# A change to a kernel

A Trainium2 kernel in Tile. Each change is traced through the code before it is run; then its result is given, and at the end why.

## The inputs

From the reference program:

~~~python
D_MODEL = 1024
BATCH = 1
SEQ = 256
DEPTH = 1
HEAD_DIM = 64
ATTN_HEADS = 8
ATTN_WIDTH = ATTN_HEADS * HEAD_DIM
ROPE_DIM = HEAD_DIM // 4
ROPE_THETA = 500000.0
DILATED_PATTERNS = ((128, 1), (512, 4), (2048, 16))
HG_HEADS = 4
HG_EXPAND = 128
HG_VDIM = 128
HG_KDIM = HG_HEADS * HG_EXPAND
HG_WIDTH = HG_HEADS * HG_VDIM
HG_CHUNK = 64
MIX_WIDTH = ATTN_WIDTH + HG_WIDTH
IN_SIZES = (ATTN_WIDTH, ATTN_WIDTH, ATTN_WIDTH, HG_KDIM, HG_KDIM, HG_WIDTH, HG_WIDTH)
IN_COLS = sum(IN_SIZES)
D_FF = 2816
EPS = 1e-6
NEG_INF = -1e30
DEPTH_2 = 2
CHUNK = 64
D_A = D_MODEL // 2
S5_H = 16
S5_G = D_A // S5_H
S5_P = 64
DT_MIN = 1e-3
DT_MAX = 1e-1
D_B = D_MODEL - D_A
POOL_WINDOWS = (2, 4, 8, 16)
POOL_GROUPS = len(POOL_WINDOWS)
POOL_C = D_B // POOL_GROUPS
SB_HEADS = 16
SB_HEAD_DIM = D_MODEL // SB_HEADS
SB_BLOCK = 128
N_EXPERTS = 16
N_EXPERT_GROUPS = 4
EXPERTS_PER_GROUP = N_EXPERTS // N_EXPERT_GROUPS
TOP_K = 2
D_EXPERT = 512
PLE_DIM = 256
LN_EPS = 1e-5
F32 = jnp.float32
def setup_inputs(seed=0):
    out = dict(first_inputs(seed))
    for name, value in second_inputs(seed + 1).items():
        if name != "x":
            out[name + "_2"] = value
    return out
def setup_inputs(seed=0):
    import zlib
    import numpy as np
    out = dict(_drawn_inputs(seed))
    spreads = {}
    factors = {'q_norm': 3.985,
     'k_norm': 4.227,
     's5_lambda_re_2': 64.0,
     's5_b_re_2': 3.438,
     'ffn2_norm': 3.438,
     's5_b_im_2': 6.584,
     's5_c_re_2': 2.778,
     's5_c_im_2': 3.234,
     'ln_ffn_g_2': 2.814,
     'ln_ffn_b_2': 2.954}
    for name, (base, spread) in spreads.items():
        noise = np.random.default_rng([zlib.crc32(name.encode()), seed]).standard_normal(out[name].shape)
        drawn = base * np.exp(spread * noise) if base else spread * noise
        out[name] = jnp.asarray(drawn.astype(out[name].dtype))
    for name, factor in factors.items():
        out[name] = (out[name] * factor).astype(out[name].dtype)
    return out
~~~

## The kernel

This version passes the check below. Parts that the changes do not touch are left out, as marked.

~~~python
from contextlib import ExitStack
import concourse.bass as bass
import concourse.tile as tile
from concourse import mybir
from concourse._compat import with_exitstack
F32 = mybir.dt.float32
F32R = mybir.dt.float32r
BF = mybir.dt.bfloat16
I32 = mybir.dt.int32
AF = mybir.ActivationFunctionType
OP = mybir.AluOpType
AX = mybir.AxisListType
P = 128
D = 1024
T = 256
DFF = 2816
NE = 16
DE = 512
CAP = 64
ALPHA = 4.0 ** 0.25
NEG = -1e30
C_ROPE, C_POOL, C_IOTA = 0, 32, 96
O_UNEG, O_LT, O_HG, O_LOW, O_CNT = 0, 128, 256, 384, 400
NCST, NONCE = 160, 784
V_HGO, V_PSC, V_LB0, V_LB1, V_D, V_LRE, V_LIM, V_LDT = 0, 1, 5, 9, 13, 17, 33, 49
V_G = 65
NVEC = 153
G_FFN1, G_MIX, G_FFN2 = 8, 9, 10
RING, RING3, H3 = 11, 13, 6
SPLIT = 832
PLE = (0, 0, 0, 2, 5, 8)
S5 = ("U0 U0 O0 U1 O0 O1 U1 O1 O2 V0 O2 V0 W0 W1 O3 V1 O3 V1 W2 W3 Y0 Y0 Y1 Y1 p0 p1 Y2 Y2 P4 Y3 Y3 G0 G1 "
      "P5 G2 G3 p2 p3 P6 L0 L1 L2 L3 P7 P0 P1")
MIX = ("q0 q0 q0 q0 q0 q1 q1 q1 q1 q1 A0 A1 A0 v0 A0 A1 v0 v0 v0 h0 A1 A0 h0 A0 h0 A1 A1 h0 f0 f0 A2 f0 "
       "f0 A2 d0 i0 A3 A2 A3 i0 A2 A2 A3 A3 A3 i0 i0 r0 g0 r0 r0 r0 g0 r0 g0 r0 g0 r0 P0 g0 P1 g0 P2 P3 "
       "P4 P5")
STICK = ("V0 V0 V0 V0 Q0 Q0 Q0 Q0 A0 Q1 Q1 A0 A1 Q1 A0 Q1 A1 A0 A1 A2 Q2 Q2 A1 A2 Q2 A3 A3 A2 Q2 A3 A2 A3 "
         "A4 V1 A5 V1 A4 V1 A4 V1 A5 A4 Q3 Q3 A5 Q3 Q3 A6 A5 P0 A7 P1 A6 P2 A6 P3 A7 A6 P4 A7 A7 P5")
@with_exitstack
def transformer_kernel(ctx: ExitStack, tc: tile.TileContext, A, out, stop=None):
    nc = tc.nc
    PE, V, S, G = nc.tensor, nc.vector, nc.scalar, nc.gpsimd
    cpool = ctx.enter_context(tc.tile_pool(name="cst", bufs=1))
    hpool = ctx.enter_context(tc.tile_pool(name="h", bufs=8))
    rpool = ctx.enter_context(tc.tile_pool(name="r", bufs=RING))
    xpool = ctx.enter_context(tc.tile_pool(name="x", bufs=4))
    qpool = ctx.enter_context(tc.tile_pool(name="q", bufs=9))
    mpool = ctx.enter_context(tc.tile_pool(name="m", bufs=1))
    spool = ctx.enter_context(tc.tile_pool(name="s", bufs=7))
    psum = ctx.enter_context(tc.tile_pool(name="ps", bufs=4, space=bass.MemoryType.PSUM))
    pacc = ctx.enter_context(tc.tile_pool(name="pa", bufs=4, space=bass.MemoryType.PSUM))
    def tl(pool, tag, cols, shape, dt, name, bufs=None):
# ... lines 53 to 56 left out
        t = pool.tile([P, cols], dt, tag=tag, name=name, bufs=bufs)
# ... lines 58 to 65 left out
    cur = {}
    def H(shape, dt=F32, name="h"):
        return tl(hpool, "h", 1024, shape, dt, name)
    def M(shape, dt=F32, name="m", wide=None):
        if wide is None and cur["both"]:
            cur["m_n"] = (cur.get("m_n", -1) + 1) % (H3 + RING3)
            wide = cur["m_n"] >= H3
        if wide:
            return tl(mpool, "r3", 1024, shape, dt, name, RING3)
        return tl(mpool, "m", 1024, shape, dt, name, H3)
    cur["both"] = True
    def X(shape, dt=F32, name="x"):
        return tl(xpool, "x", 1024, shape, dt, name)
    def XH(shape, dt=F32, name="xh"):
        return tl(xpool, "xh", 1024, shape, dt, name)
    def Q(shape, dt=F32, name="q"):
        return tl(qpool, "q", 512, shape, dt, name)
    def SM(shape, dt=F32, name="s"):
        return tl(spool, "s", 64, shape, dt, name)
    def PT(shape, name="pt"):
        return tl(psum, "t", 512, shape, F32, name)
    def PA(shape, name="pa"):
        return tl(pacc, "a", 512, shape, F32, name)
    LEAD_FIRST = [G,V,V,G]
    LEAD_MIX, LEAD_FFN, LEAD_S5, LEAD_STICK = [G, V, V, V], [G, V, V, V], [G, G, G, G], [G,G]
    LEND = [X, XH] * 4 + [H] * 4
    def fb(ap):
        return ap.bitcast(F32)
    first = XH([P], name="first")
    vec = cpool.tile([P, NVEC], F32, name="vec")
    cst = cpool.tile([P, NCST], F32, name="cst")
# ... lines 97 to 110 left out
    cm05 = cpool.tile([P, 4], F32, name="cm05")
    G.memset(cm05, -0.5)
    qkn = cpool.tile([P, 144], F32, name="qkn")
    hgm = cpool.tile([P, P], mybir.dt.uint8, name="hgm")
    low = cpool.tile([P, 16], mybir.dt.uint8, name="low")
    identr = cpool.tile([P, P], F32R, name="identr")
    ident = fb(identr)
    G.tensor_copy(identr, first)
    mone = cpool.tile([P, 1], F32R, name="mone")
    uneg = cpool.tile([P, P], F32R, name="uneg")
    oneb = cpool.tile([P, 1], BF, name="oneb")
    ltb = cpool.tile([P, P], BF, name="ltb")
    rw = cpool.tile([P, 8, NE], F32, name="rw")
    def late_constants():
        once = M([O_CNT], name="once")
        for i in (G.dma_start(once, A["once"][:, :O_CNT]), G.dma_start(cst, A["cst"]), G.dma_start(qkn, A["qkn"].to_broadcast([P, 144])),
                  G.dma_start(rw, A["router_w"])):
            after(i, cur["g"])
        G.tensor_copy(hgm, once[:, O_HG:O_HG + P])
        G.tensor_copy(low, once[:, O_LOW:O_LOW + 16])
        G.tensor_copy(uneg, once[:, O_UNEG:O_UNEG + P])
        G.memset(once[:, :1], -1.0)
        G.tensor_copy(mone, once[:, :1])
        G.memset(oneb, 1.0)
        G.tensor_copy(ltb, once[:, O_LT:O_LT + P])
    specs = []
    def rows(ap, r0, nr, c0, ncol):
        return ap[r0:r0 + nr * P, c0:c0 + ncol].rearrange("(k p) f -> p k f", p=P)
    def ffn_specs(n):
        w1, w3, w2 = A[n + "_w1"], A[n + "_w3"], A[n + "_w2"]
        for g in range(12):
            if g < 11:
                for w in (w1, w3):
                    for k in range(2):
                        specs.append(rows(w, k * 512, 4, g * 256, 256))
            if g > 0:
                for k in range(2):
                    specs.append(rows(w2, (g - 1) * 256 + k * P, 1, 0, 1024))
    def nat_specs(w, c0):
        for k in range(4):
            specs.append(rows(w, k * 256, 2, c0, 512))
    def tr_specs(w, c0):
        for k in range(2):
            specs.append(rows(w, k * 512, 4, c0, 256))
    def out_specs(w, nk=8):
        for k in range(nk):
            specs.append(rows(w, k * P, 1, 0, 1024))
# ... lines 158 to 176 left out
    def moe_specs(i):
        gate = [rows(A["ple_gate"][i], k * P, 1, 0, 1024) for k in range(8)]
        def up(w, p):
            for k in range(4):
                for e in (2 * p, 2 * p + 1):
                    specs.append(rows(A[w][i, e], k * 256, 2, 0, 512))
# ... lines 183 to 207 left out
    class Stream:
        def __init__(self):
            self.n, self.pos, self.tiles, self.loads = 0, 0, [], []
            self.ring, self.third, self.lent = 0, None, {}
        def slot(self, shape, name):
            if self.n in self.lent:
                return self.lent[self.n](shape, F32, name)
            self.ring += 1
            if self.third is not None and (self.ring - self.third - 1) % (RING + RING3) < RING3:
                return tl(mpool, "r3", 1024, shape, F32, name, RING3)
            return tl(rpool, "r", 1024, shape, F32, name)
        def depth(self):
            return RING + sum(n >= self.pos for n in self.lent) + (0 if self.third is None else RING3)
        def ahead(self, n):
            while self.n < min(len(specs), self.pos + n):
                ap = specs[self.n]
                t = self.slot([ap.shape[1], ap.shape[2]], f"w{self.n}")
                self.loads.append(nc.sync.dma_start(t, ap))
                self.tiles.append(t)
                self.n += 1
        def widen(self):
            self.third = self.ring
            cur["both"] = False
        def lend(self, slots, skip=0):
            self.lent.update((self.n + skip + i, slot) for i, slot in enumerate(slots))
            self.ahead(self.depth() - 1)
        def next(self):
            self.pos += 1
            self.ahead(1 if self.n < self.pos else 0)
            t = self.tiles[self.pos - 1]
            self.ahead(self.depth() - 1)
            return t
    W = Stream()
    def wsplit(eng=V):
        t = W.next()
        sh = list(t.shape[1:])
        hi, lo = XH(sh, F32R, "whi"), X(sh, F32R, "wlo")
        a = S.activation(hi, t, AF.Copy)
        if cur.get("lead_act"):
            behind = cur["lead_act"].pop(0)
            if behind:
                after(a, behind)
        if cur.get("lead"):
            eng = cur["lead"].pop(0)
            i = eng.tensor_tensor(lo, t, fb(hi), op=OP.subtract)
            if eng is V:
                after(i, cur["hold"])
            if eng is G:
                if "pow" in cur:
                    after(i, cur["pow"])
                cur["g"] = i
            return hi, lo
        i = eng.tensor_tensor(lo, t, fb(hi), op=OP.subtract)
        if eng is V and "hold" in cur:
            after(i, cur["hold"])
        return hi, lo
    def after(i, j):
        tc.add_manual_dep(i.ins, j.ins.name, mybir.DependencyInfo(
            mybir.DependencyClass.NoSync, mybir.DependencyReason.DATA), reason="order")
    def tables(name):
        i = S.preload_act_table_set(name)
        if "act" in cur:
            after(i, cur["act"])
    def split_to(hi, lo, src, scale=1.0):
        cur["act"] = S.activation(hi, src, AF.Copy if isinstance(scale, float) else AF.Identity, scale=scale)
        if isinstance(scale, float) and scale == 1.0:
            return V.tensor_tensor(lo, src, fb(hi), op=OP.subtract)
        return V.scalar_tensor_tensor(lo, src, scale, fb(hi), op0=OP.mult, op1=OP.subtract)
    def mm3(o, lh, ll, rh, rl, start, stop):
        PE.matmul(o, lh, rh, start=start, stop=False)
        PE.matmul(o, lh, rl, start=False, stop=False)
        PE.matmul(o, ll, rh, start=False, stop=stop)
    def mm(o, l, r, start=True, stop=True, **kw):
        PE.matmul(o, l, r, start=start, stop=stop, **kw)
    def rpow(o, i, eps):
        n = i.shape[-1]
        t = SM([n], name="rp")
        V.tensor_scalar(t, i, eps, None, op0=OP.add)
        cur["pow"] = G.tensor_tensor(o, t, cm05[:, :n], op=OP.pow)
    def rpow_wide(o, i, eps):
        x, t = SM([i.shape[-1]], name="rx"), SM([i.shape[-1]], name="rt")
        V.tensor_scalar(x, i, eps, None, op0=OP.add)
        S.activation(o, x, AF.Ln)
        S.activation(o, o, AF.Exp, scale=-0.5)
        V.tensor_tensor(t, o, o, op=OP.mult)
        V.scalar_tensor_tensor(t, t, -0.5, x, op0=OP.mult, op1=OP.mult)
        V.scalar_tensor_tensor(o, t, 1.5, o, op0=OP.add, op1=OP.mult)
    def transposed(src, name="xT"):
        hi = [H([4, T], F32R, name + "h") for _ in range(2)]
        lo = [H([4, T], F32R, name + "l") for _ in range(2)]
        for i in range(2):
            for kk in range(2):
                p = PT([4, P], name=name + "p")
                s = src[i][kk] if isinstance(src[i], list) else src[i][:, kk * 512:(kk + 1) * 512]
                for k in range(4):
                    PE.transpose(p[:, k, :], s[:, k * P:(k + 1) * P], ident)
                tk = slice(i * P, (i + 1) * P)
                cur["lo"] = split_to(hi[kk][:, :, tk], lo[kk][:, :, tk], p)
        return ([hi[k // 4][:, k % 4, :] for k in range(8)], [lo[k // 4][:, k % 4, :] for k in range(8)])
    def gains(row, n, behind=None):
        cur["gains"] = [H([D], name="gain") for _ in range(n)]
        for r in range(n):
            i = (nc.sync if behind else G).dma_start(cur["gains"][r], A["ln"][row + r:row + r + 1, :].to_broadcast([P, D]))
            if behind:
                after(i, behind)
    def rms_T(x, before=None):
        w = cur["gains"] if len(cur["gains"]) == 2 else [cur["gains"][0][:, j * 512:(j + 1) * 512] for j in range(2)]
        xn = [[Q([512], name="xn") for _ in range(2)] for _ in range(2)]
        for i in range(2):
# ... lines 317 to 333 left out
        xh, xl = rms_T(x, before)
# ... lines 335 to 340 left out
        acc = [[PA([512], name="yacc") for _ in range(2)] for _ in range(2)]
        def second(*groups):
            ws = [(g, hh, hl, k) + wsplit() for g, hh, hl in groups for k in range(2)]
            for i in range(2):
                c = slice(i * P, (i + 1) * P)
                order = [(w, j) for w in ws for j in range(2)]
                for (g, hh, hl, k, wh, wl), j in order:
                        d = slice(j * 512, (j + 1) * 512)
                        mm3(acc[i][j], hh[:, k, c], hl[:, k, c], wh[:, 0, d], wl[:, 0, d],
                            g == 0 and k == 0, g == 10 and k == 1)
# ... lines 351 to 374 left out
        def finish(i):
            for j in range(2):
                c = slice(j * 512, (j + 1) * 512)
                V.scalar_tensor_tensor(x[i][:, c], acc[i][j], 0.5, x[i][:, c], op0=OP.mult, op1=OP.add)
        return finish
    def natural_units(xh, xl):
        ps = [PA([512], name="nat") for _ in range(2)]
        for kk in range(4):
            wh, wl = wsplit()
            for k2 in range(2):
                k = kk * 2 + k2
                for i in range(2):
                    c = slice(i * P, (i + 1) * P)
                    mm3(ps[i], xh[k][:, c], xl[k][:, c], wh[:, k2, :], wl[:, k2, :], k == 0, k == 7)
            if kk < 3:
                yield
        return ps
    def transp_units(xh, xl):
        ws = [wsplit() for _ in range(2)]
        p = PA([2, T], name="tr")
        for sub in range(2):
            c = slice(sub * P, (sub + 1) * P)
            for k in range(8):
                wh, wl = ws[k // 4]
                mm3(p[:, sub, :], wh[:, k % 4, c], wl[:, k % 4, c], xh[k], xl[k], k == 0, k == 7)
            if sub == 0:
                yield
        return p
    def run(program, parts):
        gens = {}
        for n in program.split():
            if n not in gens:
                gens[n] = parts[n[0]](int(n[1]))
            next(gens[n], None)
        for n, g in gens.items():
            for _ in g:
                assert False, n
    def whole(units):
        try:
            while True:
                next(units)
        except StopIteration as e:
            return e.value
    def natural(xh, xl):
        return whole(natural_units(xh, xl))
    def transp(xh, xl):
        return whole(transp_units(xh, xl))
    class Project:
        def __init__(self, n=8):
            self.acc = [[PA([512], name="oacc") for _ in range(2)] for _ in range(2)]
            self.k, self.n = 0, n
        def add(self, *chunks):
            ws = [wsplit() for _ in chunks]
            for i in range(2):
                order = [(n, j) for n in range(len(chunks)) for j in range(2)]
                for n, j in order:
                        mh, ml = chunks[n]
                        c = slice(j * 512, (j + 1) * 512)
                        k = self.k + n
                        mm3(self.acc[i][j], mh[:, i * P:(i + 1) * P], ml[:, i * P:(i + 1) * P],
                            ws[n][0][:, 0, c], ws[n][1][:, 0, c], k == 0, k == self.n - 1)
            self.k += len(chunks)
        def finish(self, x, scale):
            def f(i):
                for j in range(2):
                    c = slice(j * 512, (j + 1) * 512)
                    V.scalar_tensor_tensor(x[i][:, c], x[i][:, c], scale, self.acc[i][j], op0=OP.mult, op1=OP.add)
                return x[i][:, :512], x[i][:, 512:]
            return f
    def project_out(chunks, x, scale, last=3):
        pr = Project(len(chunks))
        for c in chunks[:-last]:
            pr.add(c)
        pr.add(*chunks[-last:])
        return pr.finish(x, scale)
    def mixer(x, before):
        xh, xl = rms_T(x, before)
# ... lines 452 to 456 left out
        chunks = [(mh[k // 4][:, k % 4, :], ml[k // 4][:, k % 4, :]) for k in range(8)]
# ... lines 458 to 506 left out
        hi = M([2, 512], name="hi")
        def values(d):
            def f(c):
                ps = yield from natural_units(xh, xl)
                for i in range(2):
                    S.copy(d[:, i, :], ps[i])
            return f
# ... lines 514 to 561 left out
        def queries(_):
            for g in range(2):
                p = yield from transp_units(xh, xl)
                S.copy(hq[:, 2 * g:2 * g + 2, :], p)
                if g == 0:
                    yield
        def gates(_):
            for g in range(2):
                p = yield from transp_units(xh, xl)
                cur["act"] = S.activation(a[:, 2 * g:2 * g + 2, :], p, AF.Sigmoid)
                if g == 0:
                    yield
# ... lines 574 to 661 left out
        def project(k):
            if not pj:
                pj.append(Project())
            pj[0].add(*(chunks[j] for j in ((k,) if k < 5 else (5, 6, 7))))
            yield
# ... lines 667 to 669 left out
    def cmul(orr, oi, ar, ai, br, bi, tmp, eng=None):
        e = eng or V
        e.tensor_tensor(tmp[0], ar, br, op=OP.mult)
        e.tensor_tensor(tmp[1], ai, bi, op=OP.mult)
        e.tensor_tensor(orr, tmp[0], tmp[1], op=OP.subtract)
        e.tensor_tensor(tmp[0], ar, bi, op=OP.mult)
        e.tensor_tensor(tmp[1], ai, br, op=OP.mult)
        return e.tensor_tensor(oi, tmp[0], tmp[1], op=OP.add)
    def s5_prep(pr):
        z = M([28, 16], name="s5z", wide=True)
        lre, lim = vec[:, V_LRE:V_LRE + 16], vec[:, V_LIM:V_LIM + 16]
        dt, mag, ang, sn, cs, half = (z[:, n, :] for n in range(6))
# ... lines 682 to 687 left out
        def bcast(q):
            return q[:, :, None].to_broadcast([P, 16, 32])
# ... lines 690 to 722 left out
        def powers():
            cmul(*pw[1], lbr, lbi, lbr, lbi, t, G)
            cmul(*pw[2], *pw[1], lbr, lbi, t, G)
            cmul(*pw[3], *pw[1], *pw[1], t, G)
            G.tensor_tensor(r4, mag, mag, op=OP.mult)
            G.tensor_tensor(r4, r4, r4, op=OP.mult)
            cmul(*un[0], cs, sn, cs, sn, t, G)
            cmul(*un[1], *un[0], *un[0], t, G)
# ... lines 731 to 743 left out
                        G.tensor_copy(pr["ws"][o][:, ri, :, 3 - n, :], cur_[ri][:, 4 * o:4 * o + 4, :])
# ... lines 745 to 771 left out
        def outputs():
            pr["cy"] = [M([2, 16, 32], name="cy", wide=n < 2) for n in range(4)]
            c = pr["bc"][1]
            for n in range(4):
                tmp = M([2, 16, 32], name="ctmp", wide=True)
                tmp = [tmp[:, 0], tmp[:, 1]]
                cy = pr["cy"][n]
                cmul(cy[:, 0], cy[:, 1], c[:, 0], c[:, 1], bcast(pw[n][0]), bcast(pw[n][1]), tmp, G)
                V.tensor_scalar(cy[:, 1], cy[:, 1], -1.0, None, op0=OP.mult)
        def tables():
            E = pr["E"] = [M([16, 64], name="er", wide=True), M([16, 64], name="ei", wide=True)]
# ... lines 783 to 801 left out
    def s5_pool(x, pr, before):
        for i in range(2):
            before(i)
        xh, xl = transposed(x)
# ... lines 806 to 873 left out
        def inputs(c):
            p = yield from transp_units(xh, xl)
            S.copy(us[:, c], p)
            uT.append(us[:, c])
        def pool_inputs(c):
            p = yield from transp_units(xh, xl)
            vT.append(Q([2, T], name="vT"))
            S.copy(vT[c], p)
        mh = [H([4, T], F32R, "mh") for _ in range(2)]
        ml = [H([4, T], F32R, "ml") for _ in range(2)]
        yh, yl = [H([4, T], F32R, n) for n in ("yh", "yl")]
        def pool(g):
            p = PT([T], name="pool")
            mm(p, pw[:, g, :], pooled[g])
            split_to(mh[1][:, g, :], ml[1][:, g, :], p, vec[:, V_PSC + g:V_PSC + g + 1])
            yield
        def gelu(o):
            y = yg[o // 2][:, o % 2, :]
            S.activation(y, y, AF.Gelu_apprx_tanh)
            split_to(yh[:, o, :], yl[:, o, :], y)
            yield
# ... lines 895 to 909 left out
        def project(n):
            if not po:
                po.append(Project())
            po[0].add(*((mh[k // 4][:, (k % 4), :], ml[k // 4][:, (k % 4), :]) for k in ((n,) if n != 1 else (1, 2, 3))))
            yield
        run(S5, {"U": inputs, "V": pool_inputs, "O": octet, "W": windows, "Y": output, "p": pool, "G": gelu, "L": glu,
                 "P": project})
        return po[0].finish(x, ALPHA)
    def ln_stats(halves, eps):
        st = SM([2, 6], name="bst")
        mv = SM([2], name="bmv")
        r = SM([2], name="brs")
        for j in range(2):
            cur["bn"] = V.bn_stats(st[:, j, :], halves[j])
        V.bn_aggr(mv, st.rearrange("p a b -> p (a b)"))
        rpow(r[:, 0:1], mv[:, 1:2], eps)
        cur["hold"] = V.scalar_tensor_tensor(r[:, 1:2], mv[:, 0:1], -1.0, r[:, 0:1], op0=OP.mult, op1=OP.mult)
        return r[:, 0:1], r[:, 1:2], mv[:, 0:1]
    def column(row, k):
        return vec[:, V_G + 8 * row + k:V_G + 8 * row + k + 1]
    def layer_norm_T(x, before, row, eps, then=None):
        qs, hi, lo = [[], []], [], []
        def allocate():
            hi.extend(H([4, T], F32R, "xTh") for _ in range(2))
            lo.extend(H([4, T], F32R, "xTl") for _ in range(2))
        def split(i):
            tk = slice(i * P, (i + 1) * P)
            for kk in range(2):
                split_to(hi[kk][:, :, tk], lo[kk][:, :, tk], qs[i][kk])
        def chunks():
            return ([hi[k // 4][:, k % 4, :] for k in range(8)], [lo[k // 4][:, k % 4, :] for k in range(8)])
        def later():
            allocate()
            split(0)
            split(1)
            return chunks()
        if not then:
            allocate()
        for i in range(2):
            halves = before(i)
            r, m, _ = ln_stats(halves, eps)
            cur["z"] = S.activation(x[i][:, :512], halves[0], AF.Identity, scale=r, bias=m)
            cur["zv"] = V.tensor_scalar(x[i][:, 512:], halves[1], r, m, op0=OP.mult, op1=OP.add)
        for i in range(2):
            if then:
                then(-1 - i, qs)
            for kk in range(2):
                p = PT([4, P], name="xTp")
                for k in range(4):
                    cur["xTp"] = PE.transpose(p[:, k, :], x[i][:, (4 * kk + k) * P:(4 * kk + k + 1) * P], ident)
                q = Q([4, P], name="xTq")
                qs[i].append(q)
                for k in range(4):
                    g, b = column(row, 4 * kk + k), column(row + 1, 4 * kk + k)
                    if kk and not (then and i == 0):
                        a = V.tensor_scalar(q[:, k, :], p[:, k, :], g, b, op0=OP.mult, op1=OP.add)
                        if not then:
                            cur["hold"] = a
                    else:
                        cur["q"] = S.activation(q[:, k, :], p[:, k, :], AF.Identity, scale=g, bias=b)
            if then:
                then(i, qs)
            else:
                split(i)
        if then:
            then(2, qs)
            return later
        return chunks()
    def layer_norm_out(before, eps):
        g, b = cur["gains"]
# ... lines 980 to 982 left out
        for i in range(2):
# ... lines 984 to 993 left out
            nc.sync.dma_start(out[i * P:(i + 1) * P, SPLIT:], o[i][:, SPLIT:])
    def onehot(rk, q):
        oh = Q([2, 4 * CAP], F32R, "oh")
        iota = cst[:, C_IOTA:C_IOTA + CAP][:, None, :].to_broadcast([P, 4, CAP])
        for t in range(2):
            V.tensor_tensor(oh[:, t, :].rearrange("p (e s) -> p e s", s=CAP), iota,
                            rk[:, t, 4 * q:4 * q + 4, None].to_broadcast([P, 4, CAP]), op=OP.is_equal)
        return oh
    def router(p, parts):
# ... lines 1003 to 1012 left out
        def better(v, n):
            ge, gt = Q([n, 4, 4], name="ge"), Q([n, 4, 4], name="gt")
            a, b = v[:, :, None, :].to_broadcast([P, n, 4, 4]), v[:, :, :, None].to_broadcast([P, n, 4, 4])
            V.tensor_tensor(ge, a, b, op=OP.is_ge)
            V.tensor_tensor(gt, a, b, op=OP.is_gt)
            V.copy_predicated(ge.rearrange("p n a b -> p n (a b)"), low[:, None, :].to_broadcast([P, n, 16]),
                              gt.rearrange("p n a b -> p n (a b)"))
            c = SM([n, 4], name="better")
            V.tensor_reduce(c.rearrange("p n a -> p (n a)"), ge.rearrange("p n a b -> p (n a) b"), axis=AX.X, op=OP.add)
            return c
# ... lines 1023 to 1026 left out
        V.tensor_scalar(one, one, 0.5, None, op0=OP.is_lt)
        ob = spool.tile([P, 2, NE], BF, tag="ob", name="ob", bufs=2)
# ... lines 1029 to 1032 left out
        mm(pk[:, 0, :], ltb, ob[:, 0, :])
        mm(pk[:, 1, :], oneb.to_broadcast([P, P]), ob[:, 0, :], stop=False)
        mm(pk[:, 1, :], ltb, ob[:, 1, :], start=False)
        mm(pk[:, 2, :], oneb.to_broadcast([P, P]), ob[:, 0, :], stop=False)
        cur["rank"] = PE.matmul(pk[:, 2, :], oneb.to_broadcast([P, P]), ob[:, 1, :], start=False, stop=True)
        parts.pop(0)("score", "rank")
        rk = SM([2, NE], name="rank")
        big = SM([2, NE], name="big")
        V.tensor_scalar(big, ob, 1.0, -1000.0, op0=OP.subtract, op1=OP.mult)
        V.tensor_tensor(rk, big, pk[:, 0:2, :], op=OP.add)
        oh = [onehot(rk, 0)]
        cn = SM([1], name="cn")
        V.tensor_reduce(cn, pk[:, 2, :], axis=AX.X, op=OP.max)
        ci = spool.tile([P, 1], I32, tag="ci", name="ci", bufs=2)
        V.tensor_copy(ci, cn)
        V.tensor_tensor(sc, sc, ob, op=OP.mult)
        ws = SM([2], name="wsum")
        V.tensor_reduce(ws, sc, axis=AX.X, op=OP.add)
        V.reciprocal(ws, ws)
        V.tensor_tensor(sc, sc, ws[:, :, None].to_broadcast([P, 2, NE]), op=OP.mult)
        late = SM([2, NE], name="late")
        V.tensor_scalar(late, rk, float(CAP), None, op0=OP.is_ge)
        V.scalar_tensor_tensor(late, late, 1.0 / ALPHA, sc, op0=OP.mult, op1=OP.mult)
        return oh, rk, sc, late, ci
    def slots_T(oh, sc, p):
        t_ = PT([T + NE], name="ohTp")
        for t in range(2):
            PE.transpose(t_[:, t * P:(t + 1) * P], fb(oh[p // 2])[:, t, p % 2 * P:(p % 2 + 1) * P], ident)
        for t in range(2):
            mm(t_[:, T:], fb(oh[p // 2])[:, t, p % 2 * P:(p % 2 + 1) * P], sc[:, t, :],
               start=t == 0, stop=t == 1)
        o, g = Q([T], F32R, "ohT"), SM([1], name="sgate")
        S.copy(o, t_[:, :T])
        for h in range(2):
            r, e = slice(h * 64, (h + 1) * 64), T + 2 * p + h
            V.tensor_scalar(g[r, :], t_[r, e:e + 1], 1.0 / ALPHA, None, op0=OP.mult)
        return o, g
    def ple_projection(i, pro):
        pt = Q([2, T], name="pT")
        S.dma_start(pt, A["pT"][:, i])
        pj = [W.next() for _ in range(2)]
        def part(t, j):
            def f(act, pe=None):
                c = slice(j * 512, (j + 1) * 512)
                p = PA([512], name="pro")
                for k in range(2):
                    a = PE.matmul(p, pt[:, k, t * P:(t + 1) * P], pj[k][:, 0, c], start=k == 0, stop=k == 1)
                    if pe:
                        after(a, cur[pe])
                a = S.activation(pro[t][:, c], p, AF.Copy, scale=1.0 / ALPHA)
                after(a, cur[act])
            return f
        return [part(t, j) for t in range(2) for j in range(2)]
    def moe_layer(i, x, before, row, eps, next_gains):
        pro = [M([D], name="pro") for _ in range(2)]
        nh = [M([D], F32R, "nh") for _ in range(2)]
        nl = [M([D], F32R, "nl") for _ in range(2)]
        parts = ple_projection(i, pro)
        xg = {}
        def gather(q, oh):
            xs = [H([4, T], name="xg") for _ in range(2)]
            for k2 in range(4):
                p = PT([2, T], name="xgp")
                for s in range(2):
                    k = 2 * k2 + s
                    for n, (t, src) in enumerate(((0, nh), (0, nl), (1, nh), (1, nl))):
                        mm(p[:, s, :], src[t][:, k * P:(k + 1) * P],
                           oh[q][:, t, :],
                           start=n == 0, stop=n == 3)
                for s in range(2):
                    k = 2 * k2 + s
                    o, g, b = xs[k // 4][:, k % 4, :], column(row, k), column(row + 1, k)
                    if s:
                        cur["xgv"] = V.tensor_scalar(o, p[:, s, :], g, b, op0=OP.mult, op1=OP.add)
                    else:
                        cur["xga"] = S.activation(o, p[:, s, :], AF.Identity, scale=g, bias=b)
            for k in range(8):
                xg[q, k] = xs[k // 4][:, k % 4, :]
        lg, routed = PA([2, NE], name="lg"), []
        def then(t, qs):
# ... lines 1113 to 1118 left out
            elif t == 1:
                for u in range(2):
                    for k in range(8):
                        cur["lg"] = PE.matmul(lg[:, u, :], qs[u][k // 4][:, k % 4, :], rw[:, k, :],
                                              start=k == 0, stop=k == 7)
                        if u == 0 and k == 0:
                            after(cur["lg"], cur["xTp"])
                after(V.tensor_tensor(nl[0], x[0], fb(nh[0]), op=OP.subtract), cur["zv"])
                after(S.copy(nh[1], x[1]), cur["q"])
                G.tensor_tensor(nl[1], x[1], fb(nh[1]), op=OP.subtract)
            elif t == 2:
                routed.extend(router(lg, parts))
                W.lend(LEND)
                gather(0, routed[0])
                W.lend([H, H])
                W.lend([X,XH]*2, 18)
        xT = layer_norm_T(x, before, row, eps, then)
        oh, rk, sc, late, ci = routed
        def up(p, h, chunks=range(4)):
            for kk in chunks:
                ws = [W.next() for _ in range(2)]
                for k2 in range(2):
                    k = 2 * kk + k2
                    for e in range(2):
                        c = (p % 2) * P + e * 64
                        mm(h[e * 64:(e + 1) * 64, :], xg[p // 2, k][:, c:c + 64], ws[e][:, k2, :],
                           start=k == 0, stop=k == 7)
        def hidden(h1, h3):
            s = Q([512], name="es")
            S.activation(s, h1, AF.Silu)
            V.tensor_tensor(s, s, h3, op=OP.mult)
            return s
        def hidden_T(s):
            ht = PT([4, P], name="ehT")
            for f in range(4):
                PE.transpose(ht[:, f, :], s[:, f * P:(f + 1) * P], ident)
            hT = Q([4, P], name="ehTs")
            S.copy(hT, ht)
            return hT
        def down(p, hT, sg):
            ys = [PT([512], name="ey") for _ in range(2)]
            for f in range(4):
                ws = [W.next() for _ in range(2)]
                for j in range(2):
                    for e in range(2):
                        mm(ys[j][e * 64:(e + 1) * 64, :], hT[:, f, e * 64:(e + 1) * 64],
                           ws[e][:, 0, j * 512:(j + 1) * 512], start=f == 0, stop=f == 3)
            y = [(Q([512], F32R, "yh"), Q([512], F32R, "yl")) for _ in range(2)]
            for j in range(2):
                split_to(*y[j], ys[j], sg)
            return y
        def combine(p, y, o):
            skip = dict(skip_group_check=True) if p >= last else {}
            for t in range(2):
                o_ = o[:, t * P:(t + 1) * P]
                cs = [PT([512], name="early") for _ in range(2)] if p < last else comb[t]
                for j in range(2):
                    mm(cs[j], o_, y[j][0], start=p <= last, stop=False, **skip)
                for j in range(2):
                    mm(cs[j], o_, y[j][1], start=False, stop=p < last or p == 7, **skip)
                    if p < last:
                        d = slice(j * 512, (j + 1) * 512)
                        if p == 0:
                            V.tensor_copy(x[t][:, d], cs[j])
                        else:
                            V.tensor_tensor(x[t][:, d], x[t][:, d], cs[j], op=OP.add)
        last = len(PLE) - 3
        acc = [[PA([512], name="gacc") for _ in range(2)] for _ in range(2)]
        def gate(k):
            wh, wl = wsplit(G)
            for t in range(2):
                for j in range(2):
                    c = slice(j * 512, (j + 1) * 512)
                    tk = slice(t * P, (t + 1) * P)
                    mm3(acc[t][j], xTh[k][:, tk], xTl[k][:, tk], wh[:, 0, c], wl[:, 0, c], k == 0, k == 7)
        h1, h3 = PT([512], name="h1"), PT([512], name="h3")
        up(0, h1)
        up(0, h3)
        s = hidden(h1, h3)
        for p in range(8):
            if p == 4:
                v = nc.values_load(ci[0:1, 0:1], min_val=0, max_val=T)
                with tc.If(v > CAP):
                    overflow(i, x, nh, nl, late, row)
            if p < 7:
                h1 = PT([512], name="h1")
                up(p + 1, h1, (0, 1))
            hT = hidden_T(s)
            if p < 7:
                up(p + 1, h1, (2, 3))
            o, sg = slots_T(oh, sc, p)
            if p == 7:
                gains(*next_gains, W.loads[W.pos + 7])
            y = down(p, hT, sg)
            if p == 0:
                xTh, xTl = xT()
            if p <= last:
                for k in range(*PLE[p + 1:p + 3]):
                    gate(k)
            if p == last:
                for t in range(2):
                    for j in range(2):
                        c = slice(j * 512, (j + 1) * 512)
                        g = Q([512], name="pg")
                        S.activation(g, acc[t][j], AF.Sigmoid)
                        V.tensor_tensor(g, g, pro[t][:, c], op=OP.mult)
                        V.tensor_tensor(x[t][:, c], x[t][:, c], g, op=OP.add)
                comb = [[PA([512], name="comb") for _ in range(2)] for _ in range(2)]
            if p < 7:
                h3 = PT([512], name="h3")
                up(p + 1, h3)
                s = hidden(h1, h3)
                if p % 2 == 0 and p < 6:
                    oh.append(onehot(rk, p // 2 + 1))
                    gather(p // 2 + 1, oh)
            if p == 0:
                x[:] = [H([D], name="acc") for _ in range(2)]
            combine(p, y, o)
            if p == last:
                for t in range(2):
                    tk = slice(t * P, (t + 1) * P)
                    for k in range(8):
                        for t_ in (xTh, xTl):
                            mm(comb[t][k // 4][:, k % 4 * P:(k % 4 + 1) * P], t_[k][:, tk], identr,
                               start=False, stop=False, skip_group_check=True)
            if p == 6:
                for t in range(2):
                    xs = XH([D], F32R, "acch"), X([D], F32R, "accl")
                    split_to(*xs, x[t])
                    for part in xs:
                        for j in range(2):
                            mm(comb[t][j], identr, part[:, j * 512:(j + 1) * 512], start=False, stop=False,
                               skip_group_check=True)
        return lambda t: comb[t]
    def overflow(i, x, nh, nl, late, row):
        xf = [XH([D], name="of") for _ in range(2)]
        for t in range(2):
            V.tensor_tensor(xf[t], fb(nh[t]), fb(nl[t]), op=OP.add)
        xT = [XH([4, T], name="ofT") for _ in range(2)]
        for k in range(8):
            p = PT([2, P], name="ofp")
            for t in range(2):
                PE.transpose(p[:, t, :], xf[t][:, k * P:(k + 1) * P], ident)
            S.activation(xT[k // 4][:, k % 4, :], p.rearrange("p a b -> p (a b)"), AF.Identity,
                         scale=column(row, k), bias=column(row + 1, k))
        for e in range(NE):
            hT = X([4, T], name="ofh")
            for f2 in range(2):
                hs = []
                for w in ("moe_w1", "moe_w3"):
                    p = PT([2, T], name="ofh")
                    ws = [X([4, T], name="ofw") for _ in range(2)]
                    for k in range(2):
                        nc.sync.dma_start(ws[k], rows(A[w][i, e], k * 512, 4, f2 * 256, 256))
                    for s in range(2):
                        for k in range(8):
                            mm(p[:, s, :], ws[k // 4][:, k % 4, s * P:(s + 1) * P], xT[k // 4][:, k % 4, :],
                               start=k == 0, stop=k == 7)
                    hs.append(p)
                h = hT[:, 2 * f2:2 * f2 + 2, :]
                S.activation(h, hs[0], AF.Silu)
                V.tensor_tensor(h, h, hs[1], op=OP.mult)
            w2 = [x_([D], name="of2") for x_ in (X, X, XH, XH)]
            for f in range(4):
                nc.sync.dma_start(w2[f], A["moe_w2"][i, e, f * P:(f + 1) * P, :])
            for t in range(2):
                ys = [PT([512], name="ofy") for _ in range(2)]
                for f in range(4):
                    for j in range(2):
                        mm(ys[j], hT[:, f, t * P:(t + 1) * P], w2[f][:, j * 512:(j + 1) * 512],
                           start=f == 0, stop=f == 3)
                for j in range(2):
                    c = slice(j * 512, (j + 1) * 512)
                    V.scalar_tensor_tensor(x[t][:, c], ys[j], late[:, t, e:e + 1], x[t][:, c],
                                           op0=OP.mult, op1=OP.add)
    def stick(x, before, row, eps):
        xh, xl = layer_norm_T(x, before, row, eps)
# ... lines 1296 to 1304 left out
        oh, ol = {}, {}
        def values(c):
            ps = yield from natural_units(xh, xl)
            for t in range(2):
                S.copy(av[t][:, c * 512:(c + 1) * 512], ps[t])
        def queries(c):
            p = yield from transp_units(xh, xl)
            S.activation(qT[c // 2][:, 2 * (c % 2):2 * (c % 2) + 2, :], p, AF.Copy, scale=0.125)
            yield
            p = yield from transp_units(xh, xl)
            S.copy(kT[c // 2][:, 2 * (c % 2):2 * (c % 2) + 2, :], p)
        pr_ = []
        def project(k):
            if not pr_:
                pr_.append(Project(8))
            ks = (k,) if k < 5 else (5, 6, 7)
            pr_[0].add(*((oh[j // 4][:, j % 4, :], ol[j // 4][:, j % 4, :]) for j in ks))
            yield
# ... lines 1323 to 1335 left out
            def causal(t):
                G.affine_select(t[:, 0:3:2, :], t[:, 0:3:2, :], pattern=[[0, 2], [1, P]], base=0,
                                channel_multiplier=-1, compare_op=OP.is_gt, fill=0.0)
# ... lines 1339 to 1365 left out
    def dump(x):
        for i in range(2):
            nc.sync.dma_start(out[i * P:(i + 1) * P, :], x[i])
    W.ahead(RING)
    def both(f):
        f(0)
        f(1)
        dump(xt)
# ... lines 1374 to 1395 left out
    tk = np.arange(T)[None, :]
# ... lines 1397 to 1431 left out
    def put(c, m):
        v[:, c:c + m.shape[0]] = m.T
# ... lines 1434 to 1460 left out
def kernel(**inputs):
# ... lines 1462 to 1467 left out
    for name, a in _arrays({k: _np.asarray(v) for k, v in inputs.items()}).items():
        arrays[f"in_{name}"] = a
        aps[name] = nc.dram_tensor(f"in_{name}", a.shape, mybir.dt.from_np(a.dtype), kind="ExternalInput").ap()
    o = nc.dram_tensor("out_0", (T, D), F32, kind="ExternalOutput").ap()
# ... lines 1472 to 1476 left out
~~~

## The check

Each version is built for the chip and then run in the instruction-level simulator with its race detector on. The run must end, and the outputs must be finite and agree with the reference within bounds. A version can fail by a data race, a semaphore race, a deadlock, NaN or inf, wrong values, a read of memory that it has not written, or a refusal by the build. The simulator fills memory that was never written with NaN and refuses most reads of bytes that still belong to an earlier tile. Tile gives a tile its slot at its first write; tiles of one tag take their slots in the order in which the code first writes them, while other ready work may be reordered; a deadlock over slots is found when the kernel is built.

## Change 1, to the kernel above

~~~diff
--- before.py
+++ after.py
@@ -273,12 +273,17 @@
         if isinstance(scale, float) and scale == 1.0:
             return V.tensor_tensor(lo, src, fb(hi), op=OP.subtract)
         return V.scalar_tensor_tensor(lo, src, scale, fb(hi), op0=OP.mult, op1=OP.subtract)
+    def pinned(i):
+        if "pin" in cur:
+            if cur["pin"] is not None:
+                after(i, cur["pin"])
+            cur["pin"] = i
     def mm3(o, lh, ll, rh, rl, start, stop):
-        PE.matmul(o, lh, rh, start=start, stop=False)
-        PE.matmul(o, lh, rl, start=False, stop=False)
-        PE.matmul(o, ll, rh, start=False, stop=stop)
+        pinned(PE.matmul(o, lh, rh, start=start, stop=False))
+        pinned(PE.matmul(o, lh, rl, start=False, stop=False))
+        pinned(PE.matmul(o, ll, rh, start=False, stop=stop))
     def mm(o, l, r, start=True, stop=True, **kw):
-        PE.matmul(o, l, r, start=start, stop=stop, **kw)
+        pinned(PE.matmul(o, l, r, start=start, stop=stop, **kw))
     def rpow(o, i, eps):
         n = i.shape[-1]
         t = SM([n], name="rp")
@@ -942,7 +947,7 @@
             allocate()
             split(0)
             split(1)
-            return chunks()
+            return chunks(), (hi, lo)
         if not then:
             allocate()
         for i in range(2):
@@ -1057,7 +1062,7 @@
     def slots_T(oh, sc, p):
         t_ = PT([T + NE], name="ohTp")
         for t in range(2):
-            PE.transpose(t_[:, t * P:(t + 1) * P], fb(oh[p // 2])[:, t, p % 2 * P:(p % 2 + 1) * P], ident)
+            pinned(PE.transpose(t_[:, t * P:(t + 1) * P], fb(oh[p // 2])[:, t, p % 2 * P:(p % 2 + 1) * P], ident))
         for t in range(2):
             mm(t_[:, T:], fb(oh[p // 2])[:, t, p % 2 * P:(p % 2 + 1) * P], sc[:, t, :],
                start=t == 0, stop=t == 1)
@@ -1151,37 +1156,49 @@
         def hidden_T(s):
             ht = PT([4, P], name="ehT")
             for f in range(4):
-                PE.transpose(ht[:, f, :], s[:, f * P:(f + 1) * P], ident)
+                pinned(PE.transpose(ht[:, f, :], s[:, f * P:(f + 1) * P], ident))
             hT = Q([4, P], name="ehTs")
             S.copy(hT, ht)
             return hT
         def down(p, hT, sg):
             ys = [PT([512], name="ey") for _ in range(2)]
-            for f in range(4):
-                ws = [W.next() for _ in range(2)]
+            y = [(Q([512], F32R, "yh"), Q([512], F32R, "yl")) for _ in range(2)]
+            def part(f, j, ws):
+                for e in range(2):
+                    mm(ys[j][e * 64:(e + 1) * 64, :], hT[:, f, e * 64:(e + 1) * 64],
+                       ws[e][:, 0, j * 512:(j + 1) * 512], start=f == 0, stop=f == 3)
+            if p < 7:
+                for f in range(4):
+                    ws = [W.next() for _ in range(2)]
+                    for j in range(2):
+                        part(f, j, ws)
                 for j in range(2):
-                    for e in range(2):
-                        mm(ys[j][e * 64:(e + 1) * 64, :], hT[:, f, e * 64:(e + 1) * 64],
-                           ws[e][:, 0, j * 512:(j + 1) * 512], start=f == 0, stop=f == 3)
-            y = [(Q([512], F32R, "yh"), Q([512], F32R, "yl")) for _ in range(2)]
-            for j in range(2):
-                split_to(*y[j], ys[j], sg)
+                    split_to(*y[j], ys[j], sg)
+            else:
+                wf = [[W.next() for _ in range(2)] for _ in range(4)]
+                for j in range(2):
+                    for f in range(4):
+                        part(f, j, wf[f])
+                    split_to(*y[j], ys[j], sg)
             return y
         def combine(p, y, o):
-            skip = dict(skip_group_check=True) if p >= last else {}
-            for t in range(2):
-                o_ = o[:, t * P:(t + 1) * P]
-                cs = [PT([512], name="early") for _ in range(2)] if p < last else comb[t]
-                for j in range(2):
-                    mm(cs[j], o_, y[j][0], start=p <= last, stop=False, **skip)
-                for j in range(2):
-                    mm(cs[j], o_, y[j][1], start=False, stop=p < last or p == 7, **skip)
-                    if p < last:
+            if p < last:
+                for t in range(2):
+                    cs = [PT([512], name="early") for _ in range(2)]
+                    for n in range(2):
+                        for j in range(2):
+                            mm(cs[j], o[:, t * P:(t + 1) * P], y[j][n], start=n == 0, stop=n == 1)
+                    for j in range(2):
                         d = slice(j * 512, (j + 1) * 512)
                         if p == 0:
                             V.tensor_copy(x[t][:, d], cs[j])
                         else:
                             V.tensor_tensor(x[t][:, d], x[t][:, d], cs[j], op=OP.add)
+            else:
+                for j, t in ((j, t) for j in range(2) for t in range(2)):
+                    for n in range(2):
+                        mm(comb[t][j], o[:, t * P:(t + 1) * P], y[j][n], start=p == last and n == 0,
+                           stop=p == 7 and n == 1, skip_group_check=True)
         last = len(PLE) - 3
         acc = [[PA([512], name="gacc") for _ in range(2)] for _ in range(2)]
         def gate(k):
@@ -1191,64 +1208,80 @@
                     c = slice(j * 512, (j + 1) * 512)
                     tk = slice(t * P, (t + 1) * P)
                     mm3(acc[t][j], xTh[k][:, tk], xTl[k][:, tk], wh[:, 0, c], wl[:, 0, c], k == 0, k == 7)
+        def embedding():
+            for t in range(2):
+                for j in range(2):
+                    c = slice(j * 512, (j + 1) * 512)
+                    g = Q([512], name="pg")
+                    S.activation(g, acc[t][j], AF.Sigmoid)
+                    V.tensor_tensor(g, g, pro[t][:, c], op=OP.mult)
+                    V.tensor_tensor(x[t][:, c], x[t][:, c], g, op=OP.add)
+        def residual():
+            for kk in range(2):
+                yT = [Q([2, T], name="yT") for _ in range(2)]
+                for n in range(2):
+                    c = slice(2 * n, 2 * n + 2)
+                    V.tensor_tensor(yT[n], fb(whole_h[kk])[:, c], fb(whole_l[kk])[:, c], op=OP.add)
+                for t in range(2):
+                    pn = PT([4, P], name="yn")
+                    for k in range(4):
+                        pinned(PE.transpose(pn[:, k, :], yT[k // 2][:, k % 2, t * P:(t + 1) * P], ident))
+                    d = slice(kk * 512, (kk + 1) * 512)
+                    V.tensor_tensor(x[t][:, d], x[t][:, d], pn.rearrange("p a b -> p (a b)"), op=OP.add)
+        def collect():
+            for t in range(2):
+                xs = XH([D], F32R, "acch"), X([D], F32R, "accl")
+                split_to(*xs, x[t])
+                for part in xs:
+                    for j in range(2):
+                        mm(comb[t][j], identr, part[:, j * 512:(j + 1) * 512], start=False, stop=False,
+                           skip_group_check=True)
+        cur["pin"] = None
         h1, h3 = PT([512], name="h1"), PT([512], name="h3")
         up(0, h1)
         up(0, h3)
         s = hidden(h1, h3)
+        y = o = None
         for p in range(8):
             if p == 4:
+                del cur["pin"]
                 v = nc.values_load(ci[0:1, 0:1], min_val=0, max_val=T)
                 with tc.If(v > CAP):
                     overflow(i, x, nh, nl, late, row)
+                cur["pin"] = None
             if p < 7:
                 h1 = PT([512], name="h1")
-                up(p + 1, h1, (0, 1))
+                up(p + 1, h1)
+            if p % 2 == 0 and p < 6:
+                oh.append(onehot(rk, p // 2 + 1))
+                gather(p // 2 + 1, oh)
+            if p == 1:
+                x[:] = [H([D], name="acc") for _ in range(2)]
+            if p == last + 1:
+                residual()
+                comb = [[PA([512], name="comb") for _ in range(2)] for _ in range(2)]
+            if p > 0:
+                combine(p - 1, y, o)
+            if p == 7:
+                collect()
             hT = hidden_T(s)
-            if p < 7:
-                up(p + 1, h1, (2, 3))
             o, sg = slots_T(oh, sc, p)
             if p == 7:
                 gains(*next_gains, W.loads[W.pos + 7])
             y = down(p, hT, sg)
             if p == 0:
-                xTh, xTl = xT()
+                (xTh, xTl), (whole_h, whole_l) = xT()
             if p <= last:
                 for k in range(*PLE[p + 1:p + 3]):
                     gate(k)
             if p == last:
-                for t in range(2):
-                    for j in range(2):
-                        c = slice(j * 512, (j + 1) * 512)
-                        g = Q([512], name="pg")
-                        S.activation(g, acc[t][j], AF.Sigmoid)
-                        V.tensor_tensor(g, g, pro[t][:, c], op=OP.mult)
-                        V.tensor_tensor(x[t][:, c], x[t][:, c], g, op=OP.add)
-                comb = [[PA([512], name="comb") for _ in range(2)] for _ in range(2)]
+                embedding()
             if p < 7:
                 h3 = PT([512], name="h3")
                 up(p + 1, h3)
                 s = hidden(h1, h3)
-                if p % 2 == 0 and p < 6:
-                    oh.append(onehot(rk, p // 2 + 1))
-                    gather(p // 2 + 1, oh)
-            if p == 0:
-                x[:] = [H([D], name="acc") for _ in range(2)]
-            combine(p, y, o)
-            if p == last:
-                for t in range(2):
-                    tk = slice(t * P, (t + 1) * P)
-                    for k in range(8):
-                        for t_ in (xTh, xTl):
-                            mm(comb[t][k // 4][:, k % 4 * P:(k % 4 + 1) * P], t_[k][:, tk], identr,
-                               start=False, stop=False, skip_group_check=True)
-            if p == 6:
-                for t in range(2):
-                    xs = XH([D], F32R, "acch"), X([D], F32R, "accl")
-                    split_to(*xs, x[t])
-                    for part in xs:
-                        for j in range(2):
-                            mm(comb[t][j], identr, part[:, j * 512:(j + 1) * 512], start=False, stop=False,
-                               skip_group_check=True)
+        combine(7, y, o)
+        del cur["pin"]
         return lambda t: comb[t]
     def overflow(i, x, nh, nl, late, row):
         xf = [XH([D], name="of") for _ in range(2)]
~~~

### Trace

1. Hunks in order.
 - `pinned` is new; `mm3` and `mm` chain each PE instruction behind the previous one while `"pin" in cur`. No buffers.
 - `later()` returns `chunks(), (hi, lo)`: the four "h" tiles of xT are now also visible whole.
 - `slots_T` and `hidden_T`: transposes are pinned. PSUM tag "t".
 - `down`: for p = 7, eight stream tiles are taken first, then j is the outer loop. Tags "t", "q", and the weight ring.
 - `combine`: loops reordered; the comb path is by (j, t). Tags "t" and "a".
 - `embedding`, `residual`, `collect`: `residual` replaces the identr matmuls by transposes and adds into x. Tags "q", "t", "x", "xh".
 - Main loop: `up(p + 1, h1)` whole; `onehot` and `gather(p // 2 + 1)` moved ahead of `up(p + 1, h3)`; x accumulators allocated at p == 1; `combine` delayed one pair; pin set around the loop, removed around `tc.If`. Tags "h", "t", "a", "q".

2. The pin. `after(i, cur["pin"])` adds a NoSync edge, so while the pin is on, PE issues those instructions in code order. That covers `up`, `gather`, `down`, `gate`, `combine`, `hidden_T` and `slots_T`. The first one has `None` and adds no edge. Does the edge itself close a cycle? Each edge points to an earlier instruction, so on its own it does not. It can close one together with a slot wait, so the slots are counted below.

3. Weight order. Old: h1 chunks (0,1), h1 chunks (2,3), down, gates, h3. New: h1 chunks 0..3, down, gates, h3. `hidden_T`, `gather` and `combine` take no stream tile, so each `W.next()` returns the same spec as before. At p = 7, `wf` takes the eight tiles in f order, as the old loop did, and holds eight together; the ring alone has RING = 11. `W.loads[W.pos + 7]` is read at the same `W.pos`. This place is sound.

4. `(xTh, xTl), (whole_h, whole_l) = xT()` matches the new return value, and `layer_norm_T` without `then` still returns `chunks()` alone for `stick`. The names are bound at p = 0, before `residual` at p = 4.

5. Residual arithmetic. `yT[n]` takes columns 2n..2n+1 of hi + lo; `yT[k // 2][:, k % 2, t*P:...]` is chunk k, [P, P]; `pn` flattens to 512 columns added at `d`. VectorE reads one PSUM input and one SBUF input, a legal pair. x then carries the residual into `collect`, which enters comb through `identr`. The values agree with the old path.

6. combine. At p = 4, `combine(3)` has p == last and n == 0 with start=True per comb bank, each comb tile being its own bank; p = 7 stops at n = 1. `collect` runs after `combine(6)` and before `combine(7)`. The order of the groups holds.

7. Tag "h", 8 slots (`bufs=8`). First writes in the loop up to p = 4, new order: xg1 (p = 0, 2 tiles), xT (p = 0, 4 tiles), acc (p = 1, 2 tiles, first written by `combine(0)`), xg2 (p = 2, 2 tiles), xg3 (p = 4, 2 tiles). Before them come xg0 (2) and six tiles lent to the stream. Readers: `up(p)` reads `xg[p // 2, k]`, so xg0 serves up(0) and up(1), xg1 serves up(2) and up(3), and xg2 serves up(4) and up(5).

8. p = 0. `gather(1)` stands after `up(1, h1)` and before `down(0)` and `up(1, h3)`. xg0 is still to be read by `up(1, h3)`, so xg1 must take slots of lent tiles. Are those consumed by then? The lent indices start at `self.n`, which depends on whether `widen()` has run; that call is not printed. With depth 11 the lent H tiles fall at relative positions 20..25, consumed by the end of `up(1, h1)` at 25. With depth 24 they fall at 33..38, which `down(0)` and `up(1, h3)` read after the pinned gather. This place cannot be settled from the printed lines and is left open.

9. p = 1. xT takes four slots and acc two, the latter once `up(1, h3)` has released xg0. The pool is then xg1 2 + xT 4 + acc 2 = 8, full. Can any be released before p = 2? xT is read by `gate(0..1)` at p = 1, `gate(2..4)` at p = 2, `gate(5..7)` at p = 3, and `residual` at p = 4. acc is live to p = 7. xg1 is read by `up(2)` and `up(3)`.

10. p = 2, new order: `up(3, h1)`, `onehot`, `gather(2, oh)`, `combine(1)`, `hidden_T`, `slots_T`, `down(2)`, gates 2..4, then `up(3, h3)`. `gather(2)` opens with `xs = [H([4, T], name="xg") for _ in range(2)]` and writes xs by `V.tensor_scalar` and `S.activation`. These writes need a free "h" slot. The only tiles that could be released are xg1, and `up(3, h3)` still reads `xg[1, k]`.

11. Could PE reach `up(3, h3)` first? The gather's matmuls go through `mm`, so they are pinned ahead of it. Their outputs are PT tiles: tag "t" has 4 slots, h1 of pair 3 holds one until `hidden(h1, h3)` after `up(3, h3)`. At most three `xgp` tiles can be written; the fourth (k2 = 3) needs `xgp` 0 evacuated into `xs[0]`, which has no slot. So PE is held at the gather's fourth group, `up(3, h3)` sits behind it by the pin, and xg1 is never released.

12. In the old code `gather(p // 2 + 1, oh)` stood after `up(p + 1, h3)` and `s = hidden(h1, h3)`, so xg1 was fully read when xg2 was first written, and xg2 took its slots. There 8 tiles also fit, but never 10. The new order needs xg1, xg2, xT and acc together: 2 + 2 + 4 + 2 = 10 against 8. The left-out lines of `tl` stand around `pool.tile(..., tag=tag, bufs=bufs)`; H passes no `bufs`, so the pool's 8 applies.

13. p = 4 is less tight: `gather(3)` comes before `residual`, which is where xT is last read. xg2 is still due for `up(5, h3)`, so it needs xT's slots, while `residual`'s pinned transposes come after the gather: the same kind of cycle again.

14. Ranking. The cycle at p = 2 is certain on every schedule, as it uses only the pin edges, the 8 slots and the 4 PSUM slots. The p = 0 one depends on an unseen call and would be the same class. Nothing found gives a race or wrong values earlier. Forecast: a deadlock over "h" slots, found when the kernel is built.

Verdict before the run: it deadlocks (chance of passing: 4 in 100).

### Result

The version deadlocked.

~~~text
DeadlockException: Deadlock detected!
Tile w244_6899 (needed by I-6900, InstDMACopy from kernel.py::225) is waiting for a slot of tag 'xh' of pool 'x' (bufs=4); all of that tag's slots are held by w212_6755, w214_6759, w216_6763, w218_6767.
Tile xg_6942 (needed by I-6953, InstActivation from kernel.py::1113) is waiting for a slot of tag 'h' of pool 'h' (bufs=8); all of that tag's slots are held by w219_6769, w220_6771, w221_6773, w222_6775, w223_6823, w224_6825, xg_6777, xg_6778.
Tile xgp_6977 (needed by I-6978, InstMatmult from kernel.py::286) is waiting for a slot of tag 't' of pool 'ps' (bufs=4); all of that tag's slots are held by h1_6908, xgp_6944, xgp_6955, xgp_6966.
Tile w245_6909 (needed by I-6910, InstDMACopy from kernel.py::225) is waiting for a slot of tag 'x' of pool 'x' (bufs=4); all of that tag's slots are held by w213_6757, w215_6761, w217_6765, w243_6897.
Tile w253_7058 (needed by I-7059, InstDMACopy from kernel.py::225) is waiting for a slot of tag 'r' of pool 'r' (bufs=11); all of that tag's slots are held by w225_6827, w226_6829, w227_6831, w228_6833, w229_6841, w230_6843, w231_6849, w232_6851, w233_6857, w251_6933, w252_7052.
Tile w262_7096 (needed by I-7097, InstDMACopy from kernel.py::225) is waiting for a slot of tag 'r3' of pool 'm' (bufs=13); all of that tag's slots are held by w234_6859, w235_6865, w236_6867, w237_6873, w238_6875, w239_6881, w240_6883, w241_6889, w242_6891, w247_6917, w248_6919, w249_6925, w250_6927.
If the tiles on a line above must be live at the same time, raise bufs= for their tag or give some of them another tag.
  line 1505, in kernel: with _tile.TileContext(nc) as tc:
~~~

## Trying a fix

Step 8's p = 0 case, left open there, is the fault: xg_6942 waits behind w219 to w224 and xg_6777, xg_6778; step 11's pinned cycle appears as xgp_6977 behind h1_6908 and three xgp tiles. Gathering must follow up(p + 1, h3), also curing p = 2 and p = 4.

~~~diff
--- before.py
+++ after.py
@@ -1253,7 +1253,4 @@
                 h1 = PT([512], name="h1")
                 up(p + 1, h1)
-            if p % 2 == 0 and p < 6:
-                oh.append(onehot(rk, p // 2 + 1))
-                gather(p // 2 + 1, oh)
             if p == 1:
                 x[:] = [H([D], name="acc") for _ in range(2)]
@@ -1281,4 +1278,7 @@
                 up(p + 1, h3)
                 s = hidden(h1, h3)
+                if p % 2 == 0 and p < 6:
+                    oh.append(onehot(rk, p // 2 + 1))
+                    gather(p // 2 + 1, oh)
         combine(7, y, o)
         del cur["pin"]
~~~

After up(1, h3), the lent tiles and xg0 have been read, so xT, xg1 and acc fit 4 + 2 + 2 = 8 "h" slots; before each later gather the previous xg pair has been read. The delayed combine keeps five "q" tiles; with s and two oh tiles that is 8 of 9, and residual reaches 9. The remaining risk is a hidden cycle at p = 0, where four xTq tiles also hold "q" slots, or in the left-out lines. A pass is likely. Chance of passing: 80 in 100.

The patched version passed the check.

The pass confirms that gathering after `up(p + 1, h3)` leaves no slot cycle, though the patched version was not run on a chip. It cures the fault for the check and gives up the gather's place ahead of that `up`; the rest of the change stays. "must follow" is too strong for p = 4: with `residual` moved ahead of `onehot` and the gather, xT's four slots would serve xg3. No run tested p = 2 or p = 4 alone.

## Why change 1 failed

The deciding rule comes from the code and the message: a slot is freed only after its last reader, and here both the pin and the order of first writes within tag 't' keep that reader behind the gather. `down(0)` and `up(1, h3)` were the last readers of every tile that the new pair waited for, and both were pinned behind the gather. The earlier kernel ran the gather after `up(p + 1, h3)` and had no pin.

On a chip. The build stops while the instructions are being ordered, so no program exists and nothing reaches a chip.

The trace in hindsight. Right outcome, but the deciding steps 10 to 12 and 14 put the stall at p = 2; it came at p = 0, which step 8 left open. The p = 2 cycle was not reached, and the patched version has neither.

Step 8: its positions hold when counted from zero at the layer's first weight tile, w186, the first of the two that `ple_projection` takes. "33..38" is then w219 to w224, and `up(1, h1)` ends at 25, which is w211. The readers named for depth 24 were right.

Step 13 leaves out a link: xT's last readers in `residual` are unpinned VectorE adds, not the transposes. Its cycle still follows by count: four y tiles, o, s and two one-hots hold eight of the nine 'q' slots, so the second yT waits for a slot that only pinned instructions behind the gather can free, and no xT tile is released. That cycle was not reached either. In the patched version only one one-hot is live there, so both yT tiles fit.

The message's 'r3' holders settle that `widen()` had run, which step 8 could not see.

To carry over. When a change pins the order of one engine and moves a producer ahead of readers, count at every loop trip, the first included, which instructions free the slots the producer needs. Count tiles lent to a weight stream as holders of that tag.
